# A change to a kernel

A Trainium2 kernel in Tile. Each change is traced through the code before it is run; then its result is given, and at the end why.

## The inputs

From the reference program:

~~~python
D_MODEL = 1024
BATCH = 1
SEQ = 2048
DEPTH = 1
HEAD_DIM = 64
N_Q_HEADS = 8
N_KV_HEADS = 2
Q_PER_KV = N_Q_HEADS // N_KV_HEADS
ATTN_WIDTH = N_Q_HEADS * HEAD_DIM
KV_WIDTH = N_KV_HEADS * HEAD_DIM
WINDOW = 128
ATTN_BLOCK = 128
ROPE_THETA = 10000.0
SSM_HEADS = 8
SSM_HEAD_DIM = 64
SSM_WIDTH = SSM_HEADS * SSM_HEAD_DIM
SSM_GROUPS = 2
HEADS_PER_GROUP = SSM_HEADS // SSM_GROUPS
D_STATE = 128
CONV_WIDTH = 4
CHUNK = 128
CONV_CH = SSM_WIDTH + 2 * SSM_GROUPS * D_STATE
MIX_WIDTH = ATTN_WIDTH + SSM_WIDTH
IN_PROJ = ATTN_WIDTH + 2 * KV_WIDTH + SSM_WIDTH + CONV_CH + SSM_HEADS
D_FF = -(-8 * D_MODEL // (3 * 256)) * 256
N_MOD = 6
EPS = 1e-6
kernel_name = "hymba_swa_sink_ssd_adaln_layer"
~~~

The reference program's inputs, by name, type and shape:

~~~text
x: float32 [1, 2048, 1024]
c: float32 [1, 1024]
positions: int32 [1, 2048]
w_ada: float32 [1, 1024, 6144]
b_ada: float32 [1, 6144]
norm1_w: float32 [1, 1024]
w_in: float32 [1, 1024, 2312]
conv_w: float32 [1, 4, 1024]
conv_b: float32 [1, 1024]
dt_bias: float32 [1, 8]
a_log: float32 [1, 8]
d_skip: float32 [1, 8]
attn_sinks: float32 [1, 8]
ssm_norm_w: float32 [1, 512]
w_out: float32 [1, 1024, 1024]
norm2_w: float32 [1, 1024]
w_gate_up: float32 [1, 1024, 5632]
w_down: float32 [1, 2816, 1024]
final_norm_w: float32 [1024]
~~~

## The kernel

This version passes the check below. Parts that the changes do not touch are left out, as marked.

~~~python
import math
from contextlib import ExitStack, nullcontext
from itertools import chain
import numpy as np
import concourse.bass as bass
import concourse.tile as tile
from concourse import mybir
from concourse.masks import make_identity
from concourse._compat import with_exitstack
F32 = mybir.dt.float32
F32R = mybir.dt.float32r
I32 = mybir.dt.int32
AF = mybir.ActivationFunctionType
ALU = mybir.AluOpType
P = 128
S = 2048
D = 1024
KT = D // P
T = 512
NB = S // T
NT = T // P
FF = 2816
NF = FF // P
KP = NF // 2
CHUNKS = ((0, 4), (4, 8), (8, 11))
EPS = 1e-6
NEG = -1e30
RAW, SPLIT = 5, 6
# ... lines 29 to 39 left out
def hymba_layer(ctx, tc, xT, xtok, pos, wada, wadk, vecs, rows, wq, wkv, wz, wx, wo, wgu, wd, outT):
    nc = tc.nc
    cst = ctx.enter_context(tc.tile_pool(name="cst", bufs=1))
    wt = ctx.enter_context(tc.tile_pool(name="wt", bufs=1))
    fw = ctx.enter_context(tc.tile_pool(name="fw", bufs=1))
    mixing, projecting, widening = ExitStack(), ExitStack(), ExitStack()
    sb = mixing.enter_context(tc.tile_pool(name="mix", bufs=1, side="right"))
    xp = widening.enter_context(tc.tile_pool(name="mxp", bufs=1))
    ip = projecting.enter_context(tc.tile_pool(name="inp", bufs=1, side="right"))
    pp = ctx.enter_context(tc.tile_pool(name="pp", bufs=1, space=bass.MemoryType.PSUM))
    dr = ctx.enter_context(tc.tile_pool(name="dr", bufs=1, space=bass.MemoryType.DRAM))
    def big(tag, bufs, dt=F32, pool=sb):
        return pool.tile([P, T], dt, name=tag, tag=tag, bufs=bufs)
    def pair(tag, bufs, dt=F32R, pool=sb):
# ... lines 54 to 77 left out
    def small(shape, name, bufs=2, dt=F32, pool=sb):
# ... lines 79 to 83 left out
    posi = const([P, S // P], "posi", I32, pool=ip)
# ... lines 85 to 113 left out
    for before in (amask[:, 0:P], amask[:, 2 * P:3 * P]):
# ... lines 115 to 129 left out
    def silu_columns():
        th = tmp()[:, 0:KT]
# ... lines 132 to 138 left out
    def ada_loads(batch, ws):
        for w, src in zip(ws, wadk[batch]):
            nc.sync.dma_start(w.rearrange("p h t -> p (h t)"), src)
        return ws
    def ada_products(ws, out, ks):
        for k in ks:
            nc.tensor.matmul(out[0:1, :], ccol[:, k:k + 1], ws[k // 2][:, k % 2, :], start=k == 0, stop=k == KT - 1)
    def ada_columns(out, turned, d):
        line = tmp()[0:1, :]
# ... lines 148 to 151 left out
        for at, src in ((8 + d, got[:, 0:2]), (d, got[:, 2:4])):
            nc.vector.scalar_tensor_tensor(mod[:, at:at + 2], src, 0.5, b_ada[:, at:at + 2], ALU.mult, ALU.add)
        nc.vector.scalar_tensor_tensor(scl1[:, d:d + 2], mod[:, 8 + d:10 + d], 1.0, n1w[:, d:d + 2], ALU.add, ALU.mult)
# ... lines 155 to 157 left out
    def behind(engine):
        traced = nc.cur_bb.bb.instructions
        return tc.issue_after(next(i for i in reversed(traced) if i.engine == engine and i.name not in held_back))
    def ada_later(i):
        halves = [slice(0, T), slice(T, D)]
        ws = [big("aw", 2, pool=ip) for _ in halves]
        with behind(mybir.EngineType.SP):
            for w, hs in zip(ws, halves):
                nc.sync.dma_start(w, wada[i, :, hs])
        for _ in range(2):
            yield
        m, pt = mod[:, i:i + 1], small([P, 1], "part", 1, pool=ip)
        with behind(mybir.EngineType.DVE):
            for w, hs, src, dst in zip(ws, halves, (b_ada[:, i:i + 1], pt), (pt, m)):
                nc.vector.tensor_tensor_reduce(w, w, csil[:, hs], 0.5, src, ALU.mult, ALU.add, dst)
        yield
    dsh = const([P, 4], "dsh", pool=cst)
    scl1 = const([P, 8], "scl1", pool=ip)
    scl2 = const([P, 8], "scl2", pool=cst)
    sh1, gate1, sh2, gate2 = (mod[:, i * 8:(i + 1) * 8] for i in (0, 2, 3, 5))
    cos = const([P, S // P, HALF], "cos", pool=ip)
    sin = const([P, S // P, HALF], "sin", pool=ip)
    posf = const([P, S // P], "posf", pool=ip)
    def rope_angles(lo, hi):
        n = (hi - lo) * HALF
        def work():
            return common.m2()[:, 0:n]
        ang = work()
        nc.vector.tensor_tensor(ang.rearrange("p (t j) -> p t j", j=HALF),
                                posf[:, lo:hi].unsqueeze(2).broadcast_to([P, hi - lo, HALF]),
                                invf.unsqueeze(1).broadcast_to([P, hi - lo, HALF]), ALU.mult)
        angles = []
        for dst, turn in ((sin, 0.0), (cos, 0.25)):
            k, r = work(), work()
            nc.vector.tensor_scalar(k, ang, 1.0 / (2 * math.pi), turn, ALU.mult, ALU.add)
            nc.vector.tensor_scalar(k, k, ROUND, None, ALU.add)
            nc.vector.tensor_scalar(k, k, ROUND, turn, ALU.subtract, ALU.subtract)
            nc.vector.scalar_tensor_tensor(r, k, -TWO_PI_1, ang, ALU.mult, ALU.add)
            nc.vector.scalar_tensor_tensor(r, k, -TWO_PI_2, r, ALU.mult, ALU.add)
            nc.vector.scalar_tensor_tensor(r, k, -TWO_PI_3, r, ALU.mult, ALU.add)
            nc.vector.tensor_scalar(r, r, PI_IN, -PI_IN, ALU.min, ALU.max)
            angles.append((dst[:, lo:hi, :].rearrange("p t j -> p (t j)"), r))
        return angles
    def rope_tables(angles):
        for dst, r in angles:
            nc.scalar.activation(dst, r, AF.Sin)
    def rsqrt(y, ms, n, eng=nc.vector, tag="rsq", pool=cst):
# ... lines 205 to 208 left out
        if eng is nc.gpsimd:
            eng.tensor_scalar(xh, ms, -0.5, 0.0, ALU.mult, ALU.add)
            for _ in range(3):
# ... lines 212 to 216 left out
        for _ in range(3):
# ... lines 218 to 221 left out
    def weight(src, n, key, store, fresh=False):
        two = wt.tile([P, 2, 528], F32R, name="w", tag="w", bufs=SPLIT)
        hi, lo = two[:, 0, :n], two[:, 1, :n]
# ... lines 225 to 227 left out
        raw = wt.tile([P, 528], F32, name="raw", tag="raw", bufs=RAW)
        nc.sync.dma_start(raw[:, :n], src)
        nc.scalar.activation(hi, raw[:, :n], AF.Copy)
        nc.vector.tensor_tensor(lo, raw[:, :n], hi.bitcast(F32), ALU.subtract)
        if store:
            split_d[key] = dr.tile([P, 2, n], F32, name="w_" + "_".join(str(k) for k in key))
# ... lines 234 to 251 left out
    def root_of(st, n, eng=nc.vector):
        ms = small([P, NT], "ms", 1, pool=cst)[:, 0:n]
        return root_of_sum(ms, n, eng, st[:, 0:2 * n].rearrange("p (t k) -> p t k", k=2)[:, :, 0])
    def root_of_sum(ms, n, eng=nc.vector, total=None):
        nc.vector.tensor_scalar(ms, ms if total is None else total, 1.0 / D, EPS, ALU.mult, ALU.add)
        y = small([P, NT], "rstd", 5, pool=cst)[:, 0:n]
        rsqrt(y, ms, n, eng)
        return y
    def quick_root(st, n, pool):
        scr = small([P, 4, NT], "qr", 2, pool=pool)
# ... lines 262 to 276 left out
    def spread(y, bc=None, dg=None):
        dg = diagonal(y) if dg is None else dg
        bc = (norm_bank() if bc is None else bc)[:, 0:dg.shape[1]]
        nc.tensor.matmul(bc, ones, dg, start=True, stop=True)
        return bc
    def modulated(x, bc, scale, shift, into):
        nc.vector.scalar_tensor_tensor(x, x, scale, bc, ALU.mult, ALU.mult)
        hi, lo = into
        nc.scalar.activation(hi, x, AF.Identity, bias=shift)
        nc.vector.scalar_tensor_tensor(lo, x, shift, hi.bitcast(F32), ALU.add, ALU.subtract)
        return hi, lo
    def load_x(b, d):
        x = tmp()
        load_x.last = nc.sync.dma_start(x, xT[b, d])
        return x
    def halved(two):
        return two[:, 0, :], two[:, 1, :]
    taken = [0]
    def operand():
        group = taken[0] // 4 % 3
        taken[0] += 1
        return pair(f"hl{group}", 4, pool=xp if group == 2 else ip)
    def norm1(b, h):
        ss = small([P, 2, NT], "ssq", 1, pool=ip)
        for t in range(NT):
            for i in range(2):
                x = tmp()
                nc.sync.dma_start(x, xtok[b * NT + t, i])
                nc.scalar.activation(x, x, AF.Square, accum_out=ss[:, i, t:t + 1])
        yield
        ms = small([P, NT], "ms", 1, pool=cst)
        nc.vector.tensor_tensor(ms, ss[:, 0, :], ss[:, 1, :], ALU.add)
        y = root_of_sum(ms, NT)
        dg = diagonal(y)
# ... lines 311 to 322 stand in the diff
    xs_d = [dr.tile([8, P, T], F32, name=f"xs{b}") for b in range(NB)]
    dt_of = {}
    def staged():
        return small([P, 256], "so", 6, pool=ip)
    def rope(dst, src, heads, gt, eng=nc.gpsimd):
        s4 = src.rearrange("p (h two j) -> p h two j", two=2, j=HALF)
        d4 = dst.rearrange("p (h two j) -> p h two j", two=2, j=HALF)
        tm = big("s", 3, pool=fw)[:, :heads * 64]
        t4 = tm.rearrange("p (h two j) -> p h two j", two=2, j=HALF)
        c = cos[:, gt, :].unsqueeze(1).broadcast_to([P, heads, HALF])
        s = sin[:, gt, :].unsqueeze(1).broadcast_to([P, heads, HALF])
        for i in range(2):
            nc.vector.tensor_tensor(d4[:, :, i, :], s4[:, :, i, :], c, ALU.mult)
            nc.vector.tensor_tensor(t4[:, :, i, :], s4[:, :, 1 - i, :], s, ALU.mult)
        for i, op in ((0, ALU.subtract), (1, ALU.add)):
            eng.tensor_tensor(d4[:, :, i, :], d4[:, :, i, :], t4[:, :, i, :], op)
    def tokens(b, h, name, srcs, n, toks, bank_of=lambda i: dense()):
        per = 2 if n == 256 else 1
        banks = [bank_of(i) for i in range(len(toks) // per)]
        plan = [(i, t, banks[i // per][:, i % per * n:i % per * n + n]) for i, t in enumerate(toks)]
        for kp in range(KT // 2):
            whi, wlo = weight(srcs[kp], 2 * n, (name, kp), b == (0 if name[0] == "z" else 1) and toks[-1] == NT - 1)
            for e in range(2):
                k, cs = 2 * kp + e, slice(e * n, (e + 1) * n)
                for i, t, out in plan:
                    ts = slice(t * P, (t + 1) * P)
                    mm3(out, h[k][0][:, ts], h[k][1][:, ts], whi[:, cs], wlo[:, cs],
                        k == 0 and i % per == 0, k == KT - 1 and i % per == per - 1)
            if kp < KT // 2 - 1 and (per == 2 or kp % 2):
                yield
        return [(t, out) for _, t, out in plan]
    def queries(b, h):
        yield from two_parts(b, h, "q", wq, lambda part, t, ps: query(b, part, t, ps))
    def query(b, part, t, ps):
        q = staged()
        rope(q, ps, 4, b * NT + t)
        nc.sync.dma_start(q_d[b * NT + t][:, part * 256:part * 256 + 256], q)
    def two_parts(b, h, name, src, done):
        store, banks = b == (0 if name == "z" else 1), [None, None]
        for kh in range(2):
            for part in range(2):
                if kh == 0:
                    banks[part] = [dense(), dense()]
                outs = [banks[part][t // 2][:, t % 2 * 256:t % 2 * 256 + 256] for t in range(NT)]
                for kp in (2 * kh, 2 * kh + 1):
                    whi, wlo = weight(src[part][kp], 512, (f"{name}{part}", kp), store)
                    for e in range(2):
                        k, cs = 2 * kp + e, slice(e * 256, (e + 1) * 256)
                        for t, out in enumerate(outs):
                            ts = slice(t * P, (t + 1) * P)
                            mm3(out, h[k][0][:, ts], h[k][1][:, ts], whi[:, cs], wlo[:, cs],
                                k == 0 and t % 2 == 0, k == KT - 1 and t % 2 == 1)
                    if kp % 2 == 0:
                        yield
                if kh:
                    with urgent():
                        for t, out in enumerate(outs):
                            done(part, t, out)
                yield
    def first_columns(h):
        dt_of[0] = small([P, NT, 8], "dt", 3)
        qb, kb = [dense(), dense(), side_bank(2), side_bank(3)], [dense(), dense()]
        for k in range(KT):
            ws, e, ends = first_ws[k // 2], k % 2, (k == 0, k == KT - 1)
            cs, kvs = slice(e * 256, e * 256 + 256), slice(e * 264, e * 264 + 264)
            for t in range(NT):
# ... lines 389 to 402 left out
    def key_value(b, t, ps, eng=nc.gpsimd):
        kv = staged()
        rope(kv[:, 0:P], ps[:, 0:P], 2, b * NT + t, eng)
        nc.scalar.copy(kv[:, P:2 * P], ps[:, P:2 * P])
        nc.vector.tensor_tensor(dt_of[b][:, t, :], ps[:, 2 * P:2 * P + 8], dt_bias, ALU.add)
        nc.sync.dma_start(kv_d[b * NT + t], kv)
    def keys_values(b, h, halves=(0, 1), bank_of=lambda i: dense()):
        if b and 0 in halves:
            dt_of[b] = small([P, NT, 8], "dt", 3)
# ... lines 412 to 416 left out
    def convolved(b, h):
        ending = []
        def end(c, cv, o):
            with behind(mybir.EngineType.Activation):
                nc.scalar.activation(o, cv, AF.Tanh)
            with behind(mybir.EngineType.DVE):
# ... lines 423 to 436 left out
        for c in range(8):
            ps = dense()
            for half in range(2):
                if half:
                    if ending:
                        end(*ending.pop())
                    yield
                whi, wlo = weight(wx[c, half], T, ("x", c, half), b == 1)
                for i in range(4):
                    k = 4 * half + i
                    ws = slice(i * P, (i + 1) * P)
                    mm3(ps, whi[:, ws], wlo[:, ws], h[k][0], h[k][1], k == 0, k == KT - 1)
            with urgent():
                ending.append(evicted(c, ps))
            if c == 7:
                end(*ending.pop())
            yield
    def gated(b, h):
        def gate(part, t, ps):
# ... lines 456 to 458 left out
            nc.sync.dma_start(z_d[b * NT + t][:, part * 256:part * 256 + 256], z)
# ... lines 460 to 466 left out
    def steps(b):
        x32 = dt_of[b].rearrange("p t h -> p (t h)")
        scr = small([P, 5 * NT * 8], "stp", 2)
        u, r, s2, po, av = (scr[:, i * NT * 8:(i + 1) * NT * 8] for i in range(5))
        dt, a = small([P, NT, 8], "dtv", 1), av.rearrange("p (t h) -> p t h", h=8)
# ... lines 472 to 484 left out
        nc.vector.tensor_tensor(a, dt, neg_a.unsqueeze(1).broadcast_to([P, NT, 8]), ALU.mult)
        ahi = small([P, NT, 8], "ahi", 1, F32R)
        alo = small([P, NT, 8], "alo", 1)
# ... lines 488 to 494 left out
        ex = small([P, 3, NT, 8], "ex", 1)
# ... lines 496 to 501 left out
    def attentions(b, m):
# ... lines 503 to 518 left out
        def load(t):
            q, kv = m.m2(), m.m1()
            nc.sync.dma_start(kv, kv_d[b * NT + t])
            nc.sync.dma_start(q, q_d[b * NT + t])
            return q, kv
        held, nxt = None, load(0)
        yield
        for t in range(NT):
            gt, (q, kv) = b * NT + t, nxt
# ... lines 528 to 544 left out
            for pair_of in range(2):
                sms.extend(scores(m, st, qhi, qlo, slots, mask, pair_of))
                probabilities(st, sms, slots, pair_of)
                if pair_of and t + 1 < NT:
                    nxt = load(t + 1)
# ... lines 550 to 558 left out
    def scores(m, st, qhi, qlo, slots, mask, pair_of):
# ... lines 560 to 562 left out
        banks = [bank("am", 1), bank("at", 1)]
        for e in range(2):
            js = slice((2 * pair_of + e) * P, (2 * pair_of + e + 1) * P)
            for n, (q, h) in enumerate(((qhi, 0), (qhi, 1), (qlo, 0))):
                for r in range(2):
                    rs = slice(r * 64, (r + 1) * 64)
                    nc.tensor.matmul(banks[r][:, 2 * e * P:(2 * e + ns) * P], q[rs, js],
# ... lines 570 to 572 left out
        for e in range(2):
            sm = m.m2().rearrange("p (r s k) -> p r s k", r=2, k=P)
            for r in range(2):
                i = 2 * (2 * pair_of + e) + r
                sc = banks[r][:, 2 * e * P:(2 * e + ns) * P].rearrange("p (s k) -> p s k", k=P)
                nc.vector.tensor_tensor_reduce(sm[:, r, 0:ns, :], sc, mask, 1.0, sinks[:, i:i + 1],
                                               ALU.add, ALU.max, mx[:, i:i + 1])
            sms.append(sm)
# ... lines 581 to 605 left out
        for s, slot in enumerate(slots):
# ... lines 607 to 611 left out
    def ssds(b, stepping, m):
        def load(t):
# ... lines 614 to 616 left out
            nc.sync.dma_start(z, z_d[b * NT + t])
            return [xl[:, c, :] for c in range(8)], z
        nxt = load(0)
# ... lines 620 to 652 left out
        for t in range(NT):
            ts = slice(t * P, (t + 1) * P)
            x, z = nxt
# ... lines 656 to 695 left out
            ms.append(decays(u, cbt[:, 1, :]))
            if t + 1 < NT:
                nxt = load(t + 1)
# ... lines 699 to 703 left out
            new = big("state", 2)
            if old is not None:
                nc.gpsimd.tensor_tensor(by_head(new), by_head(old), bc64(etot), ALU.mult)
                nc.vector.tensor_tensor(new, new, st, ALU.add)
            else:
                nc.vector.tensor_copy(new, st)
            carry["state"] = new
# ... lines 711 to 724 left out
            rsqrt(rs, ss, 2, nc.vector if t == NT - 1 else nc.gpsimd, "rss", sb)
            out = (y, o, ts, rs)
            yield
        for _ in range(2):
            yield
        normed(out[0], out[3])
        for _ in range(2):
# ... lines 732 to 734 left out
    def mixed(b, mix, cs, into):
        got = []
        for c in cs:
            hi, lo = into(c)
            nc.sync.dma_start(lo.bitcast(F32), spill[b][c])
            got.append((hi, lo))
        def split():
            for n, (hi, lo) in enumerate(got):
                nc.scalar.activation(hi, lo.bitcast(F32), AF.Copy)
                nc.vector.tensor_tensor(lo, lo.bitcast(F32), hi.bitcast(F32), ALU.subtract)
                mix.append((hi, lo))
# ... lines 746 to 748 left out
    def out_proj(b, y_of, mix, bank_of, acc, norm=None, each=lambda c: None):
        nxt = load_x(b, 0) if b < 2 else None
        for c in range(KT):
            ps, x = bank_of(c), nxt
            for half in range(2):
                if half:
                    if b > 1:
                        x = load_x(b, c)
                    else:
                        nxt = load_x(b, c + 1) if c < KT - 1 else None
                    yield
                whi, wlo = weight(wo[c, half], T, ("o", c, half), b == 0, b > 1)
                for i in range(4):
                    k = 4 * half + i
                    ws = slice(i * P, (i + 1) * P)
                    mm3(ps, whi[:, ws], wlo[:, ws], mix[k][0], mix[k][1], k == 0, k == KT - 1)
# ... lines 765 to 771 left out
        if norm is None:
            pending.append([3 if b else 9, root])
        else:
            for _ in range(2):
# ... lines 776 to 778 left out
    act_d = [{n: dr.tile([KP, P, T], F32, name=f"act{s}_{n}") for n in ("b11", "b21", "b22", "t1", "t2", "t3", "t4")}
             for s in range(2)]
    held = {}
    def halves(x, eng):
        two = wt.tile([P, 2, 528], F32R, name="w", tag="w", bufs=SPLIT)
        hi, lo = two[:, 0, 0:T], two[:, 1, 0:T]
# ... lines 785 to 787 left out
    def load_w(src):
        raw = wt.tile([P, 528], F32, name="raw", tag="raw", bufs=RAW)[:, 0:T]
        nc.sync.dma_start(raw, src)
        return raw
    def operand_tiles(ops, pool, names, bufs=None):
        for n in names:
            ops[n] = [pair("b", bufs or 4 * len(names), pool=pool) for _ in range(4)]
# ... lines 795 to 800 left out
    def scaled(s, k, bc, which, h=None):
        h = h or fetched_mid(s, k, which)
        for i, j in which:
            d, x = k + 4 * i, h[i, j]
            nc.vector.scalar_tensor_tensor(x, x, scl2[:, d:d + 1], bc[j], ALU.mult, ALU.mult)
        return h
    def shifted(into, x, sh):
        hi, lo = into
        nc.scalar.activation(hi, x, AF.Identity, bias=sh)
        nc.vector.scalar_tensor_tensor(lo, x, sh, hi.bitcast(F32), ALU.add, ALU.subtract)
    def kept(into, x, eng=nc.gpsimd):
        hi, lo = into
# ... lines 813 to 816 left out
    def operands_first(s, ops, bc, halves=(0, 1)):
# ... lines 818 to 820 left out
        for k in range(4):
            nxt = fetched_mid(s, k + 1, which) if k < 3 else None
            with behind(mybir.EngineType.DVE):
                h = scaled(s, k, bc, which, x)
            x = nxt
            for i in halves:
                nc.sync.dma_start(scaled_d[s][i][k], h[i, 0])
            for i in halves:
                shifted(ops[("b11", "b21")[i]][k], h[i, 0], shift_of(k, i))
# ... lines 830 to 832 left out
    def fetched_scaled(src, x=None):
        x = tmp() if x is None else x
        nc.sync.dma_start(x, src)
        return x
    def operands_between(s, ops, bc):
        def load(k):
            return fetched_mid(s, k, ((0, 1),)), fetched_scaled(scaled_d[s][0][k])
        nxt = load(0)
        yield
        for k in range(4):
            (x, x00), nxt = nxt, load(k + 1) if k < 3 else None
            with behind(mybir.EngineType.DVE):
                h = scaled(s, k, bc, ((0, 1),), x)
# ... lines 846 to 849 left out
    raw_d = [[dr.tile([P, T], F32, name=f"raw_{n}{k}") for n in ("b22", "t3", "t2", "t4")] for k in range(4)]
    def sums_ahead(s, bc):
        def load(k):
            h = fetched_mid(s, k, ((1, 1),))
            for at, src in (((0, 1), scaled_01[k]), ((0, 0), scaled_d[s][0][k]), ((1, 0), scaled_d[s][1][k])):
                h[at] = fetched_scaled(src)
            return h
        def summed(k, h):
            with behind(mybir.EngineType.DVE):
                scaled(s, k, bc, ((1, 1),), h)
# ... lines 860 to 864 left out
        held = [load(0)]
        yield
        held.append(load(1))
        yield
        for k in range(4):
            got = summed(k, held.pop(0))
            if k < 3:
                for to, x in zip(raw_d[k], got):
                    nc.sync.dma_start(to, x)
            else:
                sums_ahead.last = dict(zip(("b22", "t3", "t2", "t4"), got))
            yield
            if k < 2:
                held.append(load(k + 2))
                yield
    def operands_kept(ops):
        names = tuple(zip(("t2", "t3", "b22", "t4"), (2, 1, 0, 3)))
        for n, src in names:
            for k in range(3):
                scaled.last = nc.sync.dma_start(ops[n][k][1].bitcast(F32), raw_d[k][src])
        for n, _ in names:
            eng = nc.gpsimd if n == "t4" else nc.vector
            for k in range(4):
                x = ops[n][k][1].bitcast(F32) if k < 3 else sums_ahead.last[n]
                if n == "b22":
# ... lines 890 to 892 left out
    def operands_last(s, ops, bc):
        for k in range(4):
# ... lines 895 to 898 left out
            h.update(scaled(s, k, bc, ((1, 1), (0, 1))))
            shifted(ops["b22"][k], h[1, 1], shift_of(k, 1))
# ... lines 901 to 919 left out
    def quad(s, f, ops, banks, fresh, behind):
        with tc.issue_after(scaled.last.ins) if behind else nullcontext():
            a11, a21, a22, a12 = (load_w(wgu[f, u, half]) for u, half in ((0, 0), (1, 0), (1, 1), (0, 1)))
        w11 = halves(a11, nc.vector)
        s1, s2, s3, s4 = (big("s", 3, pool=fw) for _ in range(4))
# ... lines 925 to 935 left out
        pa, pb, pc, pd = banks
# ... lines 937 to 943 left out
        product(pa, w12, ops["b21"], False)
# ... lines 945 to 948 left out
        turns = ((pb, ws2, "t2", True), (pd, ws3, "t3", True), (pc, ws4, "b22", False), (pa, w22, "t4", True))
        if fresh:
            for k in range(4):
                for out, w, name, new in turns:
                    product(out, w, ops[name], new, (k,))
                if k < 3:
                    yield
        def turn(i):
            if not fresh:
                out, w, name, new = turns[i]
                product(out, w, ops[name], new)
        def keep(name, x):
            nc.sync.dma_start(act_d[s][name][f // 2], x)
# ... lines 962 to 973 left out
        if f % 2:
            b11, b12 = held[s]
            keep("b22", g2)
# ... lines 977 to 984 left out
        if f % 2:
            keep("b21", g1)
# ... lines 987 to 989 left out
            keep("b11", g1)
            nc.vector.tensor_tensor(u3, g2, g1, ALU.subtract)
            keep("t1", u3)
            held[s] = g1, g2
        yield
    finish_of = {}
    sum_d = {n: dr.tile([4, P, KP * P], F32, name=f"wd_{n}") for n in ("s1", "s2", "s3", "s4")}
    first_d = dr.tile([4, P, T], F32, name="first_d")
    def weight_sums(pool):
        n = KP * P // 4
        for c in range(4):
            for q in range(4):
                cs = slice(q * n, (q + 1) * n)
                a11, a21, a22, a12 = (small([P, n], "ws", 4, pool=pool) for _ in range(4))
                with behind(mybir.EngineType.SP):
                    for x, (i, h) in ((a11, (0, 0)), (a21, (1, 0)), (a22, (1, 1)), (a12, (0, 1))):
                        nc.sync.dma_start(x, wd[c + 4 * i, h][:, cs])
                yield
                with behind(mybir.EngineType.DVE):
                    nc.vector.tensor_tensor(a11, a11, a21, ALU.subtract)
                    nc.vector.tensor_tensor(a21, a21, a22, ALU.add)
                    nc.vector.tensor_tensor(a22, a22, a11, ALU.subtract)
                    nc.vector.tensor_tensor(a12, a12, a22, ALU.subtract)
                for x, name in ((a11, "s3"), (a21, "s1"), (a22, "s2"), (a12, "s4")):
                    nc.sync.dma_start(sum_d[name][c][:, cs], x)
                yield
    def tokens_of(s, name, pool, n):
# ... lines 1017 to 1028 stand in the diff
            raw = wt.tile([P, 528], F32, name="raw", tag="raw", bufs=RAW)[:, 0:n]
            nc.sync.dma_start(raw, src(c)[:, lo * P:hi * P])
            two = wt.tile([P, 2, 528], F32R, name="w", tag="w", bufs=SPLIT)
            w = two[:, 0, 0:n], two[:, 1, 0:n]
            nc.scalar.activation(w[0], raw, AF.Copy)
            nc.vector.tensor_tensor(w[1], raw, w[0].bitcast(F32), ALU.subtract)
            for k in range(lo, hi):
                ws = slice((k - lo) * P, (k - lo + 1) * P)
                for x, y in ((0, 0), (0, 1), (1, 0)):
                    mm3.last = nc.tensor.matmul(ps, w[x][:, ws], act[k][y], start=new and k == 0 and x + y == 0,
                                                stop=k == KP - 1 and x == 1, skip_group_check=True)
            if hi == KP:
                done(c, ps)
            yield
    class pairs:
        def __init__(self, s):
            self.s, self.x, self.u2, self.u3, self.banks, self.acc = s, {}, {}, {}, {}, {}
            self.pool = None
        def residual(self, i, j, c):
            x = self.x[i, j, c] = big("x2", 16, pool=self.pool) if self.pool else tmp()
            nc.sync.dma_start(x, mid[2 * self.s + j][c + 4 * i])
            return x
        def stage(self, name, act):
            s = self.s
            names = ("b11", "b21", "t4", "t2", "t3", "t1", "b22")
            src = ((0, 0), (0, 1), (1, 1), "s2", "s3", "s1", "s4")[names.index(name)]
            def of(c):
                return sum_d[src][c] if isinstance(src, str) else wd[c + 4 * src[0], src[1]]
# ... lines 1057 to 1061 left out
            def spilled(i, j, c):
                nc.sync.dma_start(mid[2 * s + j][c + 4 * i], self.x.pop((i, j, c)))
# ... lines 1064 to 1069 left out
            def done(c, ps):
                if name == "b11":
                    u = self.u2[c] = big("u", 8, pool=self.pool) if self.pool else tmp()
                    nc.scalar.activation(u, ps, AF.Copy)
                    if not self.pool:
                        nc.sync.dma_start(first_d[c], self.u2.pop(c))
                elif name in ("b21", "t4"):
# ... lines 1077 to 1083 left out
                        u = self.u2[c] = big("u", 8, pool=self.pool)
                        nc.sync.dma_start(u, first_d[c])
                    nc.vector.tensor_tensor(self.u2[c], self.u2[c], ps, ALU.add)
                    for i in range(2):
                        if (i, 0, c) not in self.x:
                            self.residual(i, 0, c)
                elif name == "t3":
                    u = self.u3[c] = big("u", 8, pool=self.pool)
                    nc.vector.tensor_tensor(u, self.u2[c], ps, ALU.add)
                    added(1, 0, c, u)
                    for i in range(2):
                        squared(i, 0, c)
                    if c == 3:
                        finish_of[2 * s] = final(2 * s, self.tiles(0), slice(0, T), self.acc[0])
                elif name == "t1":
                    self.residual(1, 1, c)
                    self.residual(0, 1, c)
                    y = tmp()
                    nc.vector.tensor_tensor(y, self.u3[c], ps, ALU.add)
                    added(1, 1, c, y)
                    if s == 0:
                        squared(1, 1, c)
                else:
                    nc.vector.tensor_tensor(self.u2[c], self.u2[c], ps, ALU.add)
                    added(0, 1, c, self.u2[c])
                    squared(0, 1, c)
                    if c == 3:
# ... lines 1111 to 1117 stand in the diff
            pool, kept_w, late = self.pool, {}, []
            whole = big("sqs", 1, pool=pool)
            for c in range(4):
                square_into(whole, self.x[1, 1, c], c == 0)
            halves_of = [slice(0, T // 2), slice(T // 2, T)]
            accs, m = [side_bank(0), side_bank(1)], T // 2 // P
            ends = [final(3, self.tiles(1), ts, accs[i], i == 1) for i, ts in enumerate(halves_of)]
            def ready(c):
                for lo, hi in CHUNKS:
                    n = (hi - lo) * P
                    raw = wt.tile([P, 528], F32, name="raw", tag="raw", bufs=RAW)[:, 0:n]
                    nc.sync.dma_start(raw, of(c)[:, lo * P:hi * P])
                    w0, w1 = (x[:, 0:n] for x in pair("a", KP + 1, pool=pool))
                    nc.scalar.activation(w0, raw, AF.Copy)
                    nc.vector.tensor_tensor(w1, raw, w0.bitcast(F32), ALU.subtract)
                    kept_w[c, lo] = w0, w1
            def summed(part, x, first, end):
                for t in range(m):
                    nc.tensor.matmul(accs[part][:, 2 * t:2 * t + 2], x[:, t * P:(t + 1) * P], ones[:, 0:2],
                                     start=first and t == 0, stop=end and t == m - 1, skip_group_check=True)
            def done(part, c, ps):
                ts = halves_of[part]
                u, x = self.u2[c][:, ts], self.x[0, 1, c][:, ts]
                nc.vector.tensor_tensor(u, u, ps, ALU.add)
                nc.vector.scalar_tensor_tensor(x, u, gate(0, c), x, ALU.mult, ALU.add)
                n2 = big("s", 3, pool=fw)[:, 0:T // 2]
                nc.scalar.activation(n2, x, AF.Square)
                if c < 2:
                    nc.gpsimd.tensor_tensor(whole[:, ts], whole[:, ts], n2, ALU.add)
                elif c == 2:
                    late.append(lambda: (summed(part, whole[:, ts], True, False), summed(part, n2, False, False)))
                else:
                    late.append(lambda: summed(part, n2, False, True))
            ready(0)
            for part, ts in enumerate(halves_of):
                for c in range(4):
                    ps = self.banks[c][:, ts]
                    if part == 0 and c < 3:
                        ready(c + 1)
                    for at, (lo, hi) in enumerate(CHUNKS):
# ... lines 1158 to 1163 left out
                        if at == 1:
                            while late:
                                late.pop(0)()
                        step = part * (3 * c + at)
                        for _ in range((step == 2 or step > 3) + (step == 6)):
                            next(ends[0], None)
                        yield
                    done(part, c, ps)
            while late:
                late.pop(0)()
            drain(ends[0])
            drain(ends[1])
    def final(b, x2, ts, acc, last=False):
        pool = final.pool
        y = rstd(acc[:, ts], st=side_bank(2)) if b < NB - 1 else quick_root(acc, ts.stop // P - ts.start // P, pool)
        yield
        bc = spread(y, bc=side_bank(2 if last else 3))
        if b == NB - 1:
            yield
        for d in range(KT):
            x, o = x2[d][:, ts], tmp()[:, ts]
            nc.vector.scalar_tensor_tensor(o, x, fw_[:, d:d + 1], bc, ALU.mult, ALU.mult)
            (nc.scalar if last and d % 2 else nc.sync).dma_start(outT[b, d][:, ts], o)
            if b == NB - 1:
                yield
        yield
    def norm_of(b):
        if b in finish_of:
            with tc.issue_after(mm3.last.ins):
                next(finish_of[b], None)
    def drain(side):
        for _ in side:
            pass
    def opening():
        h, x0 = [], []
        for d in range(KT):
            x = extra.m2()
            x0.append(x)
            nc.sync.dma_start(x, xT[0, d])
# ... lines 1203 to 1209 stand in the diff
            nc.scalar.activation(sq, x0[d], AF.Square)
            for t in range(NT):
                nc.tensor.matmul(st[:, 2 * t:2 * t + 2], sq[:, t * P:(t + 1) * P], ones[:, 0:2], start=d == 0 and t == 0,
                                 stop=d == KT - 1 and t == NT - 1, skip_group_check=True)
        rope_tables(angles)
        def fetched(kp):
            raws = [wt.tile([P, 528], F32, name="raw", tag="raw", bufs=RAW)[:, 0:n] for n in (T, T, 528)]
            for raw, src in zip(raws, (wq[0][kp], wq[1][kp], wkv[kp])):
                fetched.last = nc.sync.dma_start(raw, src)
            return raws
        def rows_of(d, tile):
            got = [tile().rearrange("p h t -> p (h t)").bitcast(F32) for _ in range(2)]
            for w, i in zip(got, (8 + d, d)):
                nc.sync.dma_start(w, wada[i])
            return got
        def reduced(i, w):
            nc.vector.tensor_tensor_reduce(w, w, csil, 0.5, b_ada[:, i:i + 1], ALU.mult, ALU.add, mod[:, i:i + 1])
        def scale_of(d):
            nc.vector.scalar_tensor_tensor(scl1[:, d:d + 1], mod[:, 8 + d:9 + d], 1.0, n1w[:, d:d + 1],
                                           ALU.add, ALU.mult)
        def vectors(d, rows):
            reduced(8 + d, rows[0])
            reduced(d, rows[1])
            scale_of(d)
        def pair_ready(kp, raws):
            ds, ws, xs = (2 * kp, 2 * kp + 1), [], []
            for raw in raws:
                two = wt.tile([P, 2, 528], F32R, name="w", tag="w", bufs=SPLIT)
                ws.append((two[:, 0, 0:raw.shape[1]], two[:, 1, 0:raw.shape[1]]))
            for i in range(2):
                nc.scalar.activation(ws[i][0], raws[i], AF.Copy)
            for d in ds:
                x = tmp()
                nc.vector.scalar_tensor_tensor(x, x0[d], scl1[:, d:d + 1], bc, ALU.mult, ALU.mult)
                h.append(operand())
                nc.scalar.activation(h[d][0], x, AF.Identity, bias=sh1[:, d:d + 1])
                xs.append(x)
            nc.scalar.activation(ws[2][0], raws[2], AF.Copy)
            for i, d in enumerate(ds):
                nc.vector.tensor_tensor(ws[i][1], raws[i], ws[i][0].bitcast(F32), ALU.subtract)
                nc.vector.scalar_tensor_tensor(h[d][1], xs[i], sh1[:, d:d + 1], h[d][0].bitcast(F32), ALU.add, ALU.subtract)
            last = nc.vector.tensor_tensor(ws[2][1], raws[2], ws[2][0].bitcast(F32), ALU.subtract)
            pair_done[0] = last
            first_ws.append(ws)
# ... lines 1254 to 1257 left out
        for _ in range(4):
            taken[0] += 1
            spare.append(ip.tile([P, 2, T], F32R, name="hl0", tag="hl0", bufs=4).bitcast(F32))
        first = ada_loads(0, spare)
        rows4, rows5 = rows_of(4, extra.m4), rows_of(5, extra.m4)
        line = side_bank(0)
        reduced(8, rows0[0])
        bc = spread(root_of(st, NT), bc=side_bank(1))
# ... lines 1266 to 1271 left out
        raws.append(fetched(1))
        rows6, rows7 = rows_of(6, common.m4), rows_of(7, common.m4)
        next(main)
# ... lines 1275 to 1277 left out
        next(main)
        pair_ready(1, raws[1])
        raws.append(fetched(2))
        next(main)
        next(main)
        pair_ready(2, raws[2])
        raws.append(fetched(3))
        next(main)
        next(main)
# ... lines 1287 to 1289 left out
        next(main)
        next(main)
        return h, main, fetched.last
    first_ws, pair_done = [], [None]
    with tc.manual_schedule(engines={mybir.EngineType.PE, mybir.EngineType.DVE, mybir.EngineType.SP,
                                     mybir.EngineType.Activation}):
# ... lines 1296 to 1308 left out
    y_of, sides, due, pending, ada_rest = {}, [], [0.0], [], []
    def tick(ratio):
        for entry in list(pending):
            entry[0] -= 1
            if entry[0] == 0:
                pending.remove(entry)
                entry[1]()
        if ada_rest:
            next(ada_rest[0], None)
        due[0] += ratio
        while due[0] >= 1.0:
            due[0] -= 1.0
            with urgent():
                while sides and next(sides[0], sides) is sides:
                    sides.pop(0)
    def beside(main, ratio):
        for i, _ in enumerate(main):
# ... lines 1326 to 1329 left out
    def finish(last):
        while last in sides:
            if next(sides[0], sides) is sides:
                sides.pop(0)
    def both(*gens):
        live = list(gens)
        while live:
            for g in list(live):
                if next(g, g) is g:
                    live.remove(g)
                else:
                    yield
    stepping = {}
    def prepared(b):
        before = len(nc.cur_bb.bb.instructions)
        stepping[b] = steps(b)
        next(stepping[b])
        held_back.update(i.name for i in nc.cur_bb.bb.instructions[before:])
    def norm_ahead(b, at):
        h = []
        g = norm1(b, h)
        next(g)
        pending.extend([[n, lambda: next(g)] for n in at])
        return h
    def take(g, n):
        for _ in range(n):
            next(g)
    with tc.manual_schedule(engines={mybir.EngineType.PE}):
        with tc.issue_after(first_done.ins):
            drain(main)
# ... lines 1360 to 1367 stand in the diff
        run(convolved(0, h), 0)
        sides.append(att)
        run(gated(0, h), MIX)
# ... lines 1371 to 1377 stand in the diff
        run(convolved(1, h), MIX)
        run(gated(1, h), MIX)
        mix1 = both(attentions(1, common), ssds(1, stepping[1], extra))
        sides.append(mix1)
        h = nxt
        ada_rest.append(rest)
# ... lines 1384 to 1390 stand in the diff
        g = gated(2, h)
        for _ in range(4):
            take(g, 1)
            tick(MIX2)
        split = mixed(0, mix, range(KT), lambda c: operand())
        for _ in beside(g, MIX1):
            next(split, None)
        drain(split)
        run(out_proj(0, y_of, mix, lambda c: dense(), sums()), MIX1)
        h = nxt
        run(queries(3, h), MIX1)
        run(keys_values(3, h), MIX1)
        mix, conv, begun = [], convolved(3, h), 0
        while mix1 in sides:
            take(conv, 1)
            tick(1.0)
            begun += 1
        sides.append(attentions(2, common))
        widening.close()
        early = ctx.enter_context(ExitStack())
        bp = early.enter_context(tc.tile_pool(name="b0", bufs=1, reuse_waits="tile"))
        split = mixed(1, mix, range(KT), lambda c: pair("b", 12, pool=bp))
        ops = {}
        operand_tiles(ops, bp, ("b11",), 12)
        for i in range(6):
            if i >= begun - 2:
                take(conv, 1)
            tick(0.5)
            if i > 1:
                next(split, None)
            if i == 1:
                dg = diagonal(y_of[0])
            if i == 3:
                bcs = [spread(y_of[0], bc=side_bank(2), dg=dg)]
# ... lines 1425 to 1427 left out
        for i in beside(out_proj(1, y_of, mix, lambda c: dense(), sums()), 0.5):
            if i % 3 == 0:
                next(firsts, None)
        drain(firsts)
        operand_tiles(ops, bp, ("b21", "t1"), 12)
        firsts = operands_first(0, ops, bcs, (1,))
        for i in beside(chain(conv, gated(3, h)), 0.5):
            if i == 4:
                dg = diagonal(y_of[1])
            if i == 5:
                drain(firsts)
                bcs.append(spread(y_of[1], bc=side_bank(3), dg=dg))
# ... lines 1440 to 1443 left out
            next(firsts, None)
# ... lines 1445 to 1448 left out
    def quads(s, ops, banks, behind, before_last=None):
        for f in range(NF):
            if before_last and f == NF - 1:
                before_last()
            yield from quad(s, f, ops, banks(f), s == 1 and f == 0, f == behind)
    bp = early.enter_context(tc.tile_pool(name="b0l", bufs=1, reuse_waits="tile"))
    operand_tiles(ops, bp, ("b22", "t3", "t2", "t4"))
    main = quads(0, ops, lambda f: [dense() for _ in range(4)], 1)
    next(main)
    operands_kept(ops)
    for _ in beside(main, lambda i: RATIO_UP if i >= 6 else 0):
# ... lines 1460 to 1468 left out
    def loaded(b, c):
        hi, lo = pair("mo", 11, pool=op)
# ... lines 1471 to 1474 left out
        mixes[b].append((hi, lo))
    def first_output():
        for c in range(KT):
# ... lines 1478 to 1481 left out
    def second_output():
        for c in range(3, KT):
# ... lines 1484 to 1486 left out
    def first_operands():
        bc = big("bc", 1, pool=op)
        nc.scalar.copy(bc, spread(y_of[2], bc=side_bank(3)))
        yield from operands_first(1, ops, [bc])
    def last_operands():
        bcs = [spread(y_of[2 + j], bc=side_bank(j)) for j in range(2)]
        yield from operands_last(1, ops, bcs)
    first = first_output()
    sides.append(first)
    drain(beside(main, 0.5))
    early.close()
    dn = ctx.enter_context(tc.tile_pool(name="dn", bufs=1, reuse_waits="tile"))
    down0, down1 = pairs(0), pairs(1)
    def ring(s, name, pool, n):
        act = []
        return act, (act.append(x) for x in tokens_of(s, name, pool, n))
    with tc.tile_pool(name="b1", bufs=1, reuse_waits="tile") as bp, ExitStack() as late:
        operand_tiles(ops, bp, ("b11", "b21"))
        act, coming = ring(0, "b11", dn, KP)
        second = second_output()
        for i, _ in enumerate(first):
            if i % 2:
                next(coming, None)
        next(second)
        sides[:] = [first_operands()]
        for _ in beside(second, 0.3):
            next(coming, None)
        drain(coming)
        finish(sides[0] if sides else None)
        outputs.close()
        bp = late.enter_context(tc.tile_pool(name="b1l", bufs=1, reuse_waits="tile"))
        operand_tiles(ops, bp, ("t1", "b22", "t3", "t2", "t4"))
        sides.append(last_operands())
# ... lines 1520 to 1528 stand in the diff
        finish(sides[0] if sides else None)
        act, coming = ring(0, "t2", dn, KP)
        sums_of = weight_sums(ctx.enter_context(tc.tile_pool(name="wsum", bufs=1, side="right", reuse_waits="tile")))
        for i, _ in enumerate(quads(1, ops, lambda f: [side_bank(i) if f % 2 else dense() for i in range(4)], 0)):
            if i >= 14 and i % 7 in (0, 4):
                next(sums_of, None)
            if i >= 7 * NF - 16:
                next(coming, None)
        drain(sums_of)
        drain(coming)
    dn2 = ctx.enter_context(tc.tile_pool(name="dn2", bufs=1, reuse_waits="tile"))
    down0.pool = down1.pool = final.pool = dn2
    todo = [(down0, n) for n in ("t2", "t3", "t1", "b22")]
    todo += [(down1, n) for n in ("b11", "b21", "t4", "t2", "t3", "t1", "b22")]
    rings = ((dn, KP), (dn2, KP + 1))
    for at, (d, name) in enumerate(todo):
        nxt, coming = ring(todo[at + 1][0].s, todo[at + 1][1], *rings[(at + 1) % 2]) if at + 1 < len(todo) else (None, ())
        coming = iter(coming)
        is_last = at + 1 == len(todo)
        with tc.manual_schedule(engines={mybir.EngineType.DVE, mybir.EngineType.PE}) if is_last else nullcontext():
            for i, _ in enumerate(d.stage(name, act)):
                if i in (6, 9):
                    for b in list(finish_of):
                        norm_of(b)
                next(coming, None)
        drain(coming)
        act = nxt
_OUTS = [((1, S, D), "float32")]
def _layout(x, c, positions, w_ada, b_ada, norm1_w, w_in, conv_w, conv_b, dt_bias, a_log, d_skip, attn_sinks,
# ... lines 1558 to 1560 left out
    out["xT"] = a(x[0].T.reshape(KT, P, NB, T).transpose(2, 0, 1, 3))
    out["xtok"] = a(x[0].reshape(S // P, P, 2, T).transpose(0, 2, 1, 3))
    out["pos"] = a(positions[0].reshape(S // P, P).T)
# ... lines 1564 to 1590 left out
def build(nc, arrays):
    args = [nc.dram_tensor(f"in_{n}_dram", v.shape, mybir.dt.from_np(v.dtype), kind="ExternalInput").ap()
            for n, v in arrays.items()]
    out = nc.dram_tensor("out_0_dram", (NB, KT, P, T), F32, kind="ExternalOutput").ap()
    with tile.TileContext(nc, schedule_with_timeline_sim=True) as tc:
        hymba_layer(tc, *args, out)
def kernel(**inputs):
# ... lines 1598 to 1604 left out
    return np.ascontiguousarray(got.transpose(0, 3, 1, 2)).reshape(1, S, D)
~~~

## The check

Each version is built for the chip and then run in the instruction-level simulator with its race detector on. The run must end, and the outputs must be finite and agree with the reference within bounds. A version can fail by a data race, a semaphore race, a deadlock, NaN or inf, wrong values, a read of memory that it has not written, or a refusal by the build. The simulator fills memory that was never written with NaN and refuses most reads of bytes that still belong to an earlier tile. Tile gives a tile its slot at its first write; tiles of one tag take their slots in the order in which the code first writes them, while other ready work may be reordered; a deadlock over slots is found when the kernel is built. The race detector takes semaphore waits and drains, with what follows from them, as order. Queue order serves between TensorE's matmuls and transposes, except in the row-tile case below; on another engine it does not order a compute instruction's write after an earlier compute instruction's read, whatever the distance. It also counts as data races, when nothing orders them, two engines on one PSUM bank and 32-partition quadrant, reads included; two matmuls from different row tiles of one tiling mode into one bank and quadrant; and two Pool instructions in which different Q7 cores both read or both write the same 16 partitions, the cores being counted from each operand's start partition. A wait on an engine's compute instruction covers its earlier compute instructions. Most reads of SBUF or PSUM bytes last written under another tensor's name are refused, padding included.

## Change 1, to the kernel above

~~~diff
--- before.py
+++ after.py
@@ -311,12 +311,17 @@
         yield
         bc = big("bc", 1, pool=xp)
         nc.scalar.copy(bc, spread(y, dg=dg))
-        for ds in (range(KT // 2), range(KT // 2, KT)):
-            xs = [load_x(b, d) for d in ds]
-            yield
-            for d, x in zip(ds, xs):
-                h.append(modulated(x, bc, scl1[:, d:d + 1], sh1[:, d:d + 1], operand()))
-            yield
+        xs = [load_x(b, d) for d in range(2)]
+        yield
+        for d in range(KT):
+            if d == KT // 2:
+                xs = [load_x(b, d) for d in range(d, KT)]
+                yield
+            h.append(modulated(xs.pop(0), bc, scl1[:, d:d + 1], sh1[:, d:d + 1], operand()))
+            if d + 2 < KT // 2:
+                xs.append(load_x(b, d + 2))
+            if d < KT // 2 or d == KT - 1:
+                yield
     q_d = [dr.tile([P, T], F32, name=f"q{t}") for t in range(S // P)]
     z_d = [dr.tile([P, T], F32, name=f"z{t}") for t in range(S // P)]
     kv_d = [dr.tile([P, 2 * P], F32, name=f"kv{t}") for t in range(S // P)]
@@ -1017,12 +1022,16 @@
         for k in range(KP):
             hi, lo = pair("a", n, pool=pool)
             raw = lo.bitcast(F32)
-            nc.sync.dma_start(raw, act_d[s][name][k])
+            with behind(mybir.EngineType.SP):
+                nc.sync.dma_start(raw, act_d[s][name][k])
             nc.scalar.activation(hi, raw, AF.Copy)
             nc.vector.tensor_tensor(lo, raw, hi.bitcast(F32), ALU.subtract)
             yield hi, lo
-    def steps_of(act, src, banks, new, done):
-        for c, (lo, hi) in ((c + e, chunk) for c in (0, 2) for chunk in CHUNKS for e in range(2)):
+    def steps_of(act, src, banks, new, done, across):
+        order = [(c + e, chunk) for c in (0, 2) for chunk in CHUNKS for e in range(2)]
+        if across:
+            order = [(c, chunk) for chunk in CHUNKS for c in range(4)]
+        for c, (lo, hi) in order:
             if new and lo == 0:
                 banks[c] = dense()
             ps, n = banks[c], (hi - lo) * P
@@ -1111,7 +1120,7 @@
                         finish_of[2 * s + 1] = final(2 * s + 1, self.tiles(1), slice(0, T), self.acc[1])
             if s == 1 and name == "b22":
                 return self.last(act, of, gate)
-            return steps_of(act, of, self.banks, name not in ("b21", "b22"), done)
+            return steps_of(act, of, self.banks, name not in ("b21", "b22"), done, not self.pool)
         def tiles(self, j):
             return [self.x[i, j, c] for i in range(2) for c in range(4)]
         def last(self, act, of, gate):
@@ -1203,7 +1212,7 @@
         silu_columns()
         silu_rows()
         nc.vector.tensor_copy(posf, posi)
-        angles = rope_angles(0, NT)
+        angles = rope_angles(0, S // P)
         st = side_bank(2)
         for d in range(KT):
             sq = tmp()
@@ -1360,8 +1369,7 @@
             rest = rest_of_ada()
             run(keys_values(0, h, (1,), side_bank), 0)
             with tc.issue_after(last_fetched.ins):
-                nxt = norm_ahead(1, (10, 13, 15, 19, 22))
-            pending.append([14, lambda: rope_tables(rope_angles(NT, S // P))])
+                nxt = norm_ahead(1, (10, 12, 14, 15, 16, 17, 19, 22))
         prepared(0)
         att = attentions(0, common)
         pending.append([10, lambda: next(att)])
@@ -1371,7 +1379,7 @@
         mix0 = both(att, ssds(0, stepping[0], extra))
         sides[:] = [mix0]
         h = nxt
-        nxt = norm_ahead(2, (14, 18, 20, 30, 33))
+        nxt = norm_ahead(2, (14, 17, 19, 21, 23, 25, 30, 33))
         run(queries(1, h), MIX)
         run(keys_values(1, h), MIX)
         prepared(1)
@@ -1384,7 +1392,7 @@
         run(queries(2, h), MIX2)
         run(keys_values(2, h), MIX2)
         prepared(2)
-        nxt = norm_ahead(3, (8, 13, 22, 34, 37))
+        nxt = norm_ahead(3, (8, 13, 18, 20, 22, 24, 34, 37))
         run(convolved(2, h), MIX2)
         finish(mix0)
         mix = []
@@ -1520,9 +1528,8 @@
         for name, after in (("b11", "b21"), ("b21", "t4"), ("t4", None)):
             nxt, coming = ring(0, after, dn, KP) if after else (None, None)
             for i in beside(down0.stage(name, act), 0.3):
-                if after and i in (8, 9):
-                    for _ in range(4):
-                        next(coming, None)
+                if after and i > 3:
+                    next(coming, None)
             if after:
                 drain(coming)
                 act = nxt
~~~

### Trace

1. The hunks, in order.
- `norm1`: the x tiles (`tmp()`) come two ahead for d = 0..3 and four at once for d = 4..7. There are more yields; the operand tags `hl0..2` are still used.
- `tokens_of`: the SP load into `pair("a", n)` is placed under `behind(SP)`.
- `steps_of`: a new argument `across` chooses chunk-major order. It touches `banks[c]` from `dense()`, and the `raw` and `w` tags.
- `stage`: passes `not self.pool`.
- `opening`: `rope_angles(0, S // P)` replaces `rope_angles(0, NT)`.
- The pending rope entry at 14 is removed, and the `norm_ahead` lists for 1, 2 and 3 go from five to eight entries.
- The down stage loop: one `next(coming)` for every `i > 3`, instead of four at 8 and four at 9.

2. `norm1` yield count. The old generator yields after the squares, after `dg`, then 2 per half: 6. `norm_ahead` makes one `next` plus 5 pending, 6 in all. In the new one there are two yields, one after `xs` for d = 0,1, then one after each of d = 0,1,2,3, one after the load at d == 4, and one at d == 7: 2 + 1 + 4 + 1 + 1 = 9. The new lists hold 8 entries each: (10,12,14,15,16,17,19,22), (14,17,19,21,23,25,30,33) and (8,13,18,20,22,24,34,37). One plus eight is 9, so no `StopIteration` arises and `h` has 8 entries after the last one. The last entries stay 22, 33 and 37, so `h` is complete as early as before.

3. The x list by hand. Start [x0,x1]. d=0 pops x0 and appends x2; d=1 pops x1 and appends x3; d=2 (4 < 4 false) pops x2; d=3 pops x3. The list is empty. At d=4 `xs = [load_x(b, d) for d in range(d, KT)]`: the outermost iterable is evaluated outside the comprehension, so it is range(4, 8), and the inner d does not leak. Then d=4..7 pop x4..x7, and `d + 2 < 4` is false. Each x meets its own `scl1` and `sh1` column.

4. Could `tmp` run out when the code is followed in order? The first half now has two x tiles held between ticks where it had four; the second half is unchanged at four. The number of `tmp` slots is left out. The new lines can only hold two over a longer interval, while the second half already requires four beside whatever else is live. No line that holds more `tmp` tiles in the longer interval is printed.

5. Do the earlier operand writes meet slots whose readers come later in the code? `taken` runs: spares 0..3 (group 0), h0 4..11 (groups 1, 2), h1 12..19 (0, 1), h2 20..27 (2, 0), h3 28..35 (1, 2).
- h1[0..3] reuses the spares' `hl0`. Those serve `ada_loads(0, spare)` in the opening, and the first write moves only from tick 15 to 14.
- h2[0..3] reuses h0[4..7]. `run(gated(0, h), MIX)` stands before `norm_ahead(2, ...)`, so every reader is traced.
- h3[0..3] reuses h1[4..7], last read in `run(gated(1, h), MIX)`, also before.
- Second halves keep their ticks, and `mixed(0, ...)` still takes 36 onward after tick 37 of the norm.
The slot question closes on those `run` lines. `bc` with one buffer is written once per norm and its last reader has not moved.

6. `spread` for norm 1 and norm 2 moves one tick earlier (12 for 13, 17 for 18). PE is scheduled by hand there. Its bank comes from `norm_bank()`, whose lines are left out; the only reader, `nc.scalar.copy(bc, ...)`, follows at once, so the tile has no late release. For another holder of that tag across this tick no printed line gives evidence.

7. `rope_angles(0, 16)`. n = 16 * 32 = 512. `common.m2()[:, 0:n]`: is m2 512 wide? `m.m2()` receives `q_d`, which is `[P, T]`, and it is split as r=2, two slots, k=128, so it holds 512 floats. The old second call needed 12 * 32 = 384 of the same tile. `posf` is [P, 16], copied whole from `posi`; `cos` and `sin` are [P, 16, HALF], so `dst[:, 0:16, :]` flattens to 512. Five m2 tiles are taken, as with the old first call, and the two r tiles are read by `rope_tables(angles)` after the Square loop. All 16 tables are now written before the first `rope`. Removing the pending entry loses no data: tokens 4..15 were its only product. The arithmetic per element, clamp included, is unchanged. The m2 users after tick 14 now meet less pressure.

8. `behind(SP)` in `tokens_of`. It picks the last traced SP instruction not in `held_back`, so the edge points backward in the code. Slot releases, `raw` and `w` order, and this edge all point backward as well, provided each "a" slot's readers are traced before the slot's next write. In the last stage `coming` is `()`, so no lookup occurs there. `act_d[0]["b11"]`, `["b21"]`, `["t4"]` and `["t2"]` were written by `keep` or the hidden quad lines of s = 0, before these reads.

9. The "a" ring, 11 slots in `dn`. The new order gives steps 0..3 chunk (0,4) for c=0..3, steps 4..7 chunk (4,8), steps 8..11 chunk (8,11). The last reader of act[0..3] is step 3, of act[4..7] step 7, of act[8..10] step 11. Loads: i=4,5,6,7 bring tiles 0,1,2,3, all after step 3. i=8,9,10,11 bring tiles 4..7, all after step 7. `drain(coming)` then brings 8,9,10 after step 11. Would one `next` come a step early? At i=8 tile 4 reuses act[4]'s slot, whose readers ended at step 7; the edge is met. With the old pair order, the load at i=4 would have been traced before c2 and c3 read act[0] at 6 and 7; but `not self.pool` is true here because `down0.pool` is set only after the quads. For the later todo list the pool is set, the order is the old one and rings alternate between `dn` and `dn2`.

10. Banks under `across`. `banks[c] = dense()` for c=0..3 at steps 0..3 with lo == 0. Are four dense banks available together? `b21` accumulates into the banks that `b11` opened, so four were already live at once, and `quads(0, ...)` takes four `dense()` per quad. The running side, `last_operands`, uses `side_bank(j)`. For t4, bank c waits on `b21`'s `done(c)`, traced in the previous stage.

11. Flags. `start=new and k == 0 and x + y == 0` fires once per bank at chunk 0. The Trainium skill says `first_mm` clears a whole 2 KiB bank over the written quadrants; each c has its own bank, so interleaving four groups clears nothing of another. `b21` has no start and adds where the bits stay set, after `b11`'s ACT copy has read the bank. `hi == KP` fires at steps 8..11 with c=0..3, so `done` keeps its order. Part of `done` for `b21` and `t4` is left out; its calls are now four in a row rather than two and two, and `first_d[c]` and `spilled(i, j, c)` act per c.

12. Weights: `raw` widths 512, 512, 384 with slices `lo * P:hi * P`, inside 528; every step takes its own raw and w. No tile grew and no pool gained a tag, so space is unchanged. No new engine or operand kind appears: the 512-wide `AF.Sin` and vector operations act on SBUF fp32.

13. Weighing. The riskiest new access is the early load into the "a" ring; it closes on the order `[(c, chunk) for chunk in CHUNKS for c in range(4)]` together with `i > 3`. Next is the generator count, which closes at 9. What stays open is slot pressure in hidden tags (`tmp`, `norm_bank`), with no printed line pointing to a cycle. The forecast is a pass.

Verdict before the run: it passes the check (chance of passing: 86 in 100).

### Result

The version deadlocked.

~~~text
DeadlockException: Deadlock detected!
Tile cin_7216 (needed by I-7217, InstTensorCopy from kernel.py::432) is waiting for a slot of tag 'cin' (without tag= or offset=, a tile's tag is its name) of pool 'inp' (bufs=2); all of that tag's slots are held by cin_7083, cin_7143.
Tile hl1_6142 (needed by I-6144, InstActivation from kernel.py::285) is waiting for a slot of tag 'hl1' (without tag= or offset=, a tile's tag is its name) of pool 'inp' (bufs=4); all of that tag's slots are held by hl1_5082, hl1_5173, hl1_6134, hl1_6138.
Tile m1_8202 (needed by I-8203, InstDMACopy from kernel.py::526) is waiting for a slot of tag 'm1' (without tag= or offset=, a tile's tag is its name) of pool 'mix' (bufs=3); all of that tag's slots are held by m1_7099, m1_7369, m1_7692.
Tile w_6887 (needed by I-6888, InstDMACopy from kernel.py::226) is waiting for a slot of tag 'w' (without tag= or offset=, a tile's tag is its name) of pool 'wt' (bufs=6); all of that tag's slots are held by w_6629, w_6705, w_6741, w_6843, w_6857, w_6873.
If the tiles on a line above must be live at the same time, raise bufs= for their tag or give some of them another tag.
  line 1609, in kernel: build(nc, arrays)
  line 1602, in build: with tile.TileContext(nc, schedule_with_timeline_sim=True) as tc:
~~~

## Trying a fix

The `hl1` line is the root; the `cin`, `m1` and `w` lines are likely queues behind it. Step 5 let `mixed(0, ...)` follow the whole norm. In fact the call `split = mixed(0, ...)` takes eight operands between ticks 20 and 21. Before the change they were 28..35 (`hl1`, `hl2`), then h3 took 36..39 (`hl0`) at tick 22 and 40..43 (`hl1`) at 37. The new 18 and 20 give h3[0] and h3[1] numbers 28 and 29: `hl1_5082`, `hl1_5173`. At 37, `hl1_6134` and `hl1_6138` are h3[4] and h3[5]; `hl1_6142`, h3[6], needs the slot of h3[0], whose readers (`queries(3, h)` and later) also need h3[6]. The first four operands must follow the mix's eight. No other norm shares `operand()` with a mix, so only this list needs mending.

~~~diff
--- before.py
+++ after.py
@@ -1393,5 +1393,5 @@
         run(keys_values(2, h), MIX2)
         prepared(2)
-        nxt = norm_ahead(3, (8, 13, 18, 20, 22, 24, 34, 37))
+        nxt = norm_ahead(3, (8, 13, 22, 23, 24, 25, 34, 37))
         run(convolved(2, h), MIX2)
         finish(mix0)
~~~

The mix takes 28..35 again, h3[0..3] take 36..39 in `hl0`, and h3[4..7] take 40..43 in `hl1`, where only mix tiles stood. The list keeps eight entries, so the generator still ends at 37. Two x tiles stay held from tick 13 to 25, below the four held before the change until 22. The remaining risk is a later fault, in the "a" ring or the chunk-major down stages, that this deadlock hid. Chance of passing: 85 in 100.

The patched version passed the check.

The run confirms that putting all four ticks behind the mix's draw cures the fault; the patched version was not run on a chip. The entries 22 and 24 were already behind it. The patch gives up the starts at 18 and 20, and it moves h3[2] from 22 to 24 and h3[3] from 24 to 25. The tick of the draw rests partly on left-out lines of `beside`. "Two x tiles stay held from tick 13 to 25" is wrong: after 24 only one is. Later ticks before 34 are another place likely to serve.

## Why change 1 failed

The rule comes from the message: a tile waits while all slots of its tag are held, so tiles that are needed together must fit the tag's slots. With `group = taken[0] // 4 % 3` the tags repeat every twelve draws. If the mix's eight draws fall between h3[0] and h3[4], those two are twelve draws apart and share `hl1`, whose four slots h3[4..7] need in full. So none of h3's draws may come before the mix's. Before the change, the list `(8, 13, 22, 34, 37)` drew the first four at one tick, after the mix had taken its eight.

On a chip. The build stops while the instructions are being ordered, so no program exists and nothing reaches a chip.

The trace in hindsight. Step 5 went wrong in closing with "`mixed(0, ...)` still takes 36 onward after tick 37 of the norm". The sixteen yields of `convolved(2, h)` and the loop `for _ in range(4)` put `split = mixed(0, ...)` at about tick 20, before entries 22, 34 and 37.

Its "h3 28..35 (1, 2)" is wrong with it: only h3[0] and h3[1] take 28 and 29, the mix takes 30..37, and h3[2..7] take 38..43. So "h3[0..3] reuses h1[4..7]" holds for h3[0] and h3[1] alone, and the slot question does not close on the `run` lines. The step checked that reused slots had earlier readers, but not whether the mix's draws from `taken` fall between those of h3. Step 2 counted the generator's resumes correctly, and the patched version keeps eight entries. Step 13 left open only hidden tags and ranked the "a" ring as the risk, though the ring stands unaltered in the patched version, which passed.

To carry over. When a change moves or spreads out calls that draw tags from a shared counter, list all callers in tick order and recount which tag each tile gets. Check that the tiles needed live together never exceed the slots of one tag.
